# A change to a kernel

A Trainium2 kernel in raw Bass. Each change is traced through the code before it is run; then its result is given, and at the end why.

## The inputs

From the reference program:

~~~python
D_MODEL = 1024
BATCH = 1
SEQ = 512
DEPTH = 1
CHUNK = 64
POOL_WIDTH = 1024
POOL_WINDOWS = (2, 4, 8, 16)
POOL_GROUPS = len(POOL_WINDOWS)
POOL_GROUP_WIDTH = POOL_WIDTH // POOL_GROUPS
HGRN_WIDTH = 1024
HGRN_EXPAND = 128
HGRN_HEADS = HGRN_WIDTH // HGRN_EXPAND
HGRN_HEAD_V = HGRN_WIDTH // HGRN_HEADS
MIX_WIDTH = POOL_WIDTH + HGRN_WIDTH
IN_WIDTH = 2 * POOL_WIDTH + 4 * HGRN_WIDTH
EPS = 1e-6
GRID_W = 64
CTX_LEN = 256
D_MIX = D_MODEL
C_CONV = D_MIX // 2
CONV_K = 31
N_HEADS = 8
QK_NOPE = 64
QK_ROPE = 32
V_DIM = 64
Q_LORA = 384
KV_LORA = 256
D_FF = 2816
FFN_K = 3
Q_BLOCK = 128
ROPE_THETA = 10000.0
LN_EPS = 1e-5
ALPHA = (2 * DEPTH) ** 0.25
BETA = (8 * DEPTH) ** -0.25
D_IN = 2 * C_CONV + Q_LORA + KV_LORA + QK_ROPE
SOFTMAX_SCALE = (QK_NOPE + QK_ROPE) ** -0.5
_drawn_inputs = setup_inputs
def setup_inputs(seed=0):
    out = dict(first_inputs(seed))
    for name, value in second_inputs(seed + 1).items():
        if name != "x":
            out[name + "_2"] = value
    return out
def setup_inputs(seed=0):
    import zlib
    import numpy as np
    out = dict(_drawn_inputs(seed))
    spreads = {}
    factors = {'ada_b': 4.357,
     'pool_scale': 5.366,
     'hgrn_norm_w': 4.186,
     'norm_post_w': 3.524,
     'ctx_2': 7.958,
     'b_ada_2': 3.485,
     'conv_dw_b_2': 8.0,
     'conv_ln_g_2': 7.4,
     'conv_ln_b_2': 40.026,
     'q_norm_g_2': 8.0,
     'kv_norm_g_2': 8.0,
     'b_o_2': 5.389,
     'ln1_b_2': 2.683,
     'ffn_dw_b_2': 8.0,
     'b_down_2': 5.698,
     'ln2_b_2': 2.823}
    for name, (base, spread) in spreads.items():
        noise = np.random.default_rng([zlib.crc32(name.encode()), seed]).standard_normal(out[name].shape)
        drawn = base * np.exp(spread * noise) if base else spread * noise
        out[name] = __import__('jax').numpy.asarray(drawn.astype(out[name].dtype))
    for name, factor in factors.items():
        out[name] = (out[name] * factor).astype(out[name].dtype)
    return out
~~~

## The kernel

This version passes the check below. Parts that the changes do not touch are left out, as marked.

~~~python
import numpy as np
from contextlib import ExitStack
import concourse.bass as bass
from concourse import mybir
F32 = mybir.dt.float32
F32R = mybir.dt.float32r
U8 = mybir.dt.uint8
ALU = mybir.AluOpType
ACTF = mybir.ActivationFunctionType
AX = mybir.AxisListType
MUL, ADD, SUB = ALU.mult, ALU.add, ALU.subtract
S = 512
# ... lines 13 to 25 left out
def stream_layout():
# ... lines 27 to 59 left out
    def rows(name, *tiles):
        w(*[(name, 0, r0, 2, [(c, 512)]) for r0, c in tiles])
# ... lines 62 to 94 left out
    tiles = [(2 * q, c) for c in (0, 512) for q in range(11)]
    for n in range(0, 22, 2):
        rows("w_down_2", *tiles[n:n + 2])
# ... lines 98 to 178 left out
class Banks:
# ... lines 180 to 184 left out
    def take(self, name, at=None):
        i = self.n % len(self.bufs) if at is None else at
        self.n = i + 1
        self.was[name], self.held[i], self.no[name] = self.held[i], name, i
        return self.bufs[i]
# ... lines 190 to 208 left out
NRAW, NW = 3, 4
# ... lines 210 to 276 left out
def build_in(nc, ctx, A, out, consts, masks):
# ... lines 278 to 443 left out
    def halves_of(l, *tiles):
        return [z.rearrange("p (n b) -> p n b", b=1 << l) for z in tiles]
# ... lines 446 to 569 left out
        for nb in range(4, 32):
# ... lines 571 to 637 left out
    def act_prog(e):
        a = Eng(e)
        def split(nb):
            if nb >= len(BLOCKS):
                return
            n, at, size = BLOCKS[nb]
            a.wait_ge(raw_sem(n), n)
            if nb >= NW:
                a.wait_ge(S_.p_blk, nb - NW)
            lo_ = 512 if nb < NW else 0
            a.copy(WH[nb % NW][:, lo_:size], raw_of(n)[:, at + lo_:at + size]).then_inc(S_.a_w, nb)
# ... lines 649 to 676 left out
            elif step == 16:
                a.wait_ge(S_.g_s, ("pow", h))
                a.wait_ge(S_.v_h, ("h", 3))
                for j in range(4):
                    op = a.act(XT[:, h, js(j)], aux.of(("o", h))[:, js(j)], ACTF.Identity, scale=sct(h % 2)[:, 4 + j:5 + j])
                op.then_inc(S_.a_ax, ("o", h))
        def recur(nb):
            for t in range(4):
                for h, step in heads_at(nb, t):
                    hgrn(h, step)
        def gates(h):
            Vb, Kb, Bb, Qb, Gb = head_bufs(h)
            a.act(Kb, main.of(("z", h, 1)), ACTF.Sigmoid).then_inc(S_.a_ev, ("z", h, 1))
            a.wait_ge(S_.v_s, "lb")
            a.wait_ge(S_.a_ev, ("z", h, 1))
            a.act(Bb, Kb, ACTF.Identity, bias=LB[:, h:h + 1], scale=OML[:, h:h + 1])
            a.act(Kb, Kb, ACTF.Identity, bias=OML[:, h:h + 1], scale=LT[:, h:h + 1]).then_inc(S_.a_s, ("k", h))
        def head(h, b):
            Vb, Kb, Bb, Qb, Gb = head_bufs(h)
            z = main.of(("z", h, b))
            a.wait_ge(S_.p_blk, 4 * h + b)
            if h > 1:
                a.wait_ge(S_.p_sm, ("qs", h - 2))
            if b == 0:
                a.copy(Vb, z).then_inc(S_.a_ev, ("z", h, b))
            elif b == 1:
                gates(h)
            elif b == 2:
                a.copy(Qb, z).then_inc(S_.a_ev, ("z", h, b))
            else:
                if h > 1:
                    a.wait_ge(S_.v_ax, ("dg", h - 2))
                a.act(Gb, z, ACTF.Silu).then_inc(S_.a_ev, ("z", h, b))
        a.dma(CR2[0:1, :], A["rows"][0:1, 0:D]).then_inc(S_.c, "c", by=16)
        a.dma(PC[:, :], A["params"][:, :]).then_inc(S_.par, "par", by=16)
        a.dma(IDN[:, :], consts[:, 0:128]).then_inc(S_.idn, "idn", by=16)
        a.wait_ge(S_.g_s, "npow")
        a.act(NM[:, 9:10], NPOW[:, 0:1], ACTF.Silu)
        def x_squares(i):
            a.wait_ge(S_.x[i // 2], "x")
            a.act(NORM2[i // 2], XLT[:, i, :], ACTF.Square, scale=2.0 ** -5, acc=sct(0)[:, i:i + 1]).then_inc(S_.a_s, ("xsq", i))
        x_squares(0)
        for c in range(2):
            a.wait_ge(S_.p_sm, ("c", c))
            op = a.act(ROW["c"][:, 512 * c:512 * c + 512], main.of(("z", 0, 2 + c)), ACTF.Silu)
        op.then_inc(S_.a_s, "c")
        x_squares(2)
        a.wait_ge(S_.v_s, "lt")
        a.act(LT, LT, ACTF.Exp).then_inc(S_.a_s, "lt")
        for i in range(4):
            a.wait_ge(S_.g_s, "xd")
            a.wait_ge(S_.v_s, ("xsq", 3))
            a.act(XLT[:, i, :], XLT[:, i, :], ACTF.Identity, scale=sct(0)[:, 4 + i:5 + i]).then_inc(S_.a_s, ("xs", i))
        def modulated(k):
            a.wait_ge(S_.p_sm, ("xh", k))
            a.wait_ge(S_.v_s, ("a1", k))
            a.act(U[k], aux.of(("xh", k)), ACTF.Identity, bias=M1[:, k:k + 1], scale=A1[:, k:k + 1]).then_inc(S_.a_ax, ("xh", k))
        def h_high(k):
            a.wait_ge(S_.a_ax, ("xh", k))
            a.copy(HH[:, k, :], U[k]).then_inc(S_.a_h, ("h", k))
        modulated(0)
        modulated(1)
        split(0)
        split(1)
        h_high(0)
        h_high(1)
        split(2)
        split(3)
        modulated(2)
        h_high(2)
        a.act(NM[:, 10:11], NPOW[:, 0:1], ACTF.Sigmoid)
        modulated(3)
        h_high(3)
        modulated(4)
        h_high(4)
        modulated(5)
        h_high(5)
        a.dma(MK[:, :], masks[:, :]).then_inc(S_.msk, by=16)
        a.dma(FAC[:, :], consts[:, 640:704]).then_inc(S_.msk, "m", by=16)
        modulated(6)
# ... lines 757 to 767 stand in the diff
        a.copy(head_bufs(0)[4], main.of(("z", 0, 3))).then_inc(S_.a_ev, ("z", 0, 3))
        split(NW + 1)
        split(NW + 2)
        split(NW + 3)
        for step in range(-8, 0):
            hgrn(0, step)
        for h in range(1, 8):
            for b in range(4):
                recur(4 * h + b)
                if h == 1 and b == 0:
                    a.wait_ge(S_.a_ev, ("z", 0, 3))
                    a.act(head_bufs(0)[4], head_bufs(0)[4], ACTF.Silu).then_inc(S_.a_s, "g0")
                    split(4 + NW)
                    split(5 + NW)
                    a.wait_ge(S_.crow, "cr")
                    a.act(ROW["cc"], ROW["cc"], ACTF.Silu)
                    a.act(ROW["c2"], ROW["c2"], ACTF.Silu).then_inc(S_.a_s, "c2")
                    a.wait_ge(S_.p_blk, 4)
                else:
                    if b == 0:
                        head(h - 1, 3)
                    if 4 * h + b == 5:
                        a.wait_ge(S_.p_blk, 5)
                    else:
                        after(4 * h + b)
                if b < 3:
                    head(h, b)
        def mix(kk, src, name, gate=None):
            a.wait_ge(*name)
            if gate:
                a.wait_ge(*gate)
            a.copy(mix_at(kk)[0], src).then_inc(S_.a_h, ("mix", kk))
        def tail(p, m):
            a.wait_ge(S_.v_s, ("pd", p, m))
            if p < 3:
                a.wait_ge(S_.p_blk, {2: 40, 1: 46, 0: 52}[p])
            src = UP[1 + p % 2]
            a.copy(DH[:, m, :], src[:, 16:]).then_inc(S_.a_h, ("d", p, m))
        def pool_gate(p, m, nb):
            after(nb)
            if p == 3:
                a.wait_ge(S_.p_sm, ("qs", 6))
            elif p < 2:
                a.wait_ge(S_.v_h, ("mix", 2 * (p + 2) + 1))
            a.act(GPS[p % 2][:, m, :], main.of(("gp", p, m)), ACTF.Silu).then_inc(S_.a_ev, ("gp", p, m))
        def pool_u(p, m, nb):
            after(nb)
            if m or p < 3:
                was = (p, 0) if m else (p + 1, 1)
                a.wait_ge(S_.v_s, ("pd",) + was)
            else:
                a.wait_ge(S_.p_sm, ("kt", 7))
            a.copy(UP[0][:, 16:], main.of(("u", p, m))).then_inc(S_.a_ev, ("u", p, m))
        def pool_mix(p, m, nb):
            kk = 2 * p + m
            mix(kk, GPS[p % 2][:, m, :], (S_.v_ev if p else S_.v_ax, ("pm", p, m)), None if kk >= 2 else (S_.p_blk, 53))
            split(nb + NW)
        for h in range(2):
            mix(8 + h, XT[:, h, :], (S_.v_ax, ("dg", h)))
        for m in range(2):
            recur(32 + m)
            if m == 0:
                head(7, 3)
            pool_gate(3, m, 32 + m)
        for m in range(2):
            recur(34 + m)
            if m:
                tail(3, 0)
            pool_u(3, m, 34 + m)
        for p, nb in ((2, 36), (1, 42), (0, 48)):
            recur(nb)
            pool_gate(p, 0, nb)
            tail(p + 1, 1)
            recur(nb + 1)
            pool_gate(p, 1, nb + 1)
            pool_u(p, 0, nb + 2)
            for m in range(2):
                pool_mix(p + 1, m, nb + 3 + m)
            tail(p, 0)
            pool_u(p, 1, nb + 5)
# ... lines 848 to 881 left out
        for nb in range(B_OUT, B_OUT + 14):
# ... lines 883 to 1168 left out
        for nb in range(B_O + 1, B_O + 4):
# ... lines 1170 to 1208 left out
        for nb in range(B_DOWN, len(BLOCKS) - NW):
# ... lines 1210 to 1214 left out
            r_square("f", i, 1)
        for c in range(2):
            cs = slice(512 + 256 * c, 768 + 256 * c)
            a.wait_ge(S_.v_st, ("f", "r3", c))
            a.wait_ge(S_.a_st)
            a.act(YG[3][:, 0:256], XLT[:, 3, cs], ACTF.Square, scale=2.0 ** -5, acc=LAST[:, 4 + c:5 + c]).then_inc(S_.a_st, ("f", "q3", c))
    def dve_prog(e):
        v = Eng(e)
        def split(nb):
            if nb >= len(BLOCKS):
                return
            n, at, size = BLOCKS[nb]
            v.wait_ge(S_.a_w, nb)
            i, lo_ = nb % NW, 512 if nb < NW else 0
            v.tt(WL[i][:, lo_:size], raw_of(n)[:, at + lo_:at + size], WH[i][:, lo_:size].bitcast(F32), SUB).then_inc(S_.v_w, nb)
        def after(nb):
            split(nb + NW)
            v.wait_ge(S_.p_blk, nb)
        def dot(n, i, vec):
            _, name, j0, step = LAY[n]
            j = j0 + i * step
            w = raw_of(n)[:, D * i:D * i + D]
            dst, bias = (M1, "ada_b") if name == "ada_w" else (MC if vec == "cc" else M2, "b_ada_2")
            v.wait_ge(raw_sem(n), n)
            v.wait_ge(S_.a_s, "c" if vec == "c" else "c2")
            if vec == "cc":
                v.wait_ge(S_.v_ada)
            last = (i, vec) == dots_of(n)[-1]
            v.put(lambda e: e.tensor_tensor_reduce(
                out=PROD if vec == "cc" else w, in0=w, in1=ROW[vec], scale=1.0, scalar=col(bias, j), op0=MUL, op1=ADD,
                accum_out=dst[:, j:j + 1])).then_inc(S_.v_ada, (name, j, vec), *[("item", n)] * last)
        def dots(nb, t):
            for what in DOTS.get((nb, t), ()):
                dot(*what)
        def diag(dst, cols, n, name):
            for j in range(n):
                op = v.ts(dst[:, js(j)], IDN[:, :], cols[:, j:j + 1], None, MUL)
            op.then_inc(S_.v_s, ("diag", name))
        def lo(dst, src, hi, ready, name):
            v.wait_ge(S_.a_h, ready)
            v.tt(dst, src, hi.bitcast(F32), SUB).then_inc(S_.v_h, name)
        def x_squares(i):
            v.wait_ge(S_.x[i // 2], "x")
            v.dot(NORM2[2], XLT[:, i, :], XLT[:, i, :], MUL, sct(0)[:, i:i + 1], scale=1.0 / D).then_inc(S_.v_s, ("xsq", i))
        x_squares(1)
        v.wait_ge(S_.par, "par")
        hlb = col("hgrn_lower_bounds", 0, 8)
        v.tt(LT, hlb, hlb, SUB).then_inc(S_.v_s, "lt")
        v.wait_ge(S_.v_s, ("xsq", 1))
        x_squares(3)
        v.wait_ge(S_.a_s, ("xsq", 2))
        v.wait_ge(S_.v_s, ("xsq", 3))
        v.ts(sct(0)[:, 8:12], sct(0)[:, 0:4], EPS1, None, ADD).then_inc(S_.v_s, "xv")
        def first_dots(k):
            for i, vec in dots_of(FIRST_ADA[k]):
                dot(FIRST_ADA[k], i, vec)
            v.wait_ge(S_.v_ada, ("ada_w", k, "c"))
            v.stt(A1[:, k:k + 1], M1[:, 8 + k:9 + k], 1.0, col("norm_pre_w", k), ADD, MUL).then_inc(S_.v_s, ("a1", k))
        def h_low_first(*ks):
            for k in ks:
                lo(HL[:, k, :], U[k], HH[:, k, :], ("h", k), ("h", k))
        first_dots(0)
        first_dots(1)
        v.wait_ge(S_.a_s, "lt")
        v.recip(OML, LT).then_inc(S_.v_s)
        v.wait_ge(S_.v_s)
        v.tt(LT, LT, OML, MUL).then_inc(S_.v_s)
        v.wait_ge(S_.v_s)
        v.tt(LB, LT, LT, SUB).then_inc(S_.v_s)
        v.wait_ge(S_.v_s)
        v.ts(LT, LB, 1.0, None, SUB)
        v.ts(OML, LB, -1.0, 1.0, MUL, ADD).then_inc(S_.v_s, "lb")
        split(0)
        split(1)
        first_dots(2)
        split(2)
        split(3)
        for k in (3, 4, 5):
            first_dots(k)
        h_low_first(4)
# ... lines 1295 to 1301 stand in the diff
            def up(l):
                half, blk = 1 << (l - 2), 1 << (l - 1)
                Kv, Qv = halves_of(l - 1, Kb, Qm)
                f = pairs_of(h, l - 1)
                n = 512 // blk
                if l == 2:
                    v.wait_ge(S_.p_sm, ("sc", h, 0))
                else:
                    v.wait_ge(S_.g_s, ("tot", h, l - 1))
                    v.wait_ge(S_.v_s, ("uq", h, l - 1))
                v.wait_ge(S_.a_s, ("xk", h, l - 1))
                v.tt(Kv[:, :, 0:half], Kv[:, :, 0:half], f[:, :, 1:2].broadcast_to([128, n, half]), MUL).then_inc(S_.v_s, ("uk", h, l))
                v.wait_ge(S_.a_s, ("xq", h, l - 1))
                v.tt(Qv[:, :, half:blk], Qv[:, :, half:blk], f[:, :, 0:1].broadcast_to([128, n, half]), MUL)\
                    .then_inc(S_.v_s, ("uq", h, l))
            def sc(l):
                half, blk = (0, 128) if l == 0 else (1 << (l - 1), 1 << l)
                o = AT[:, :].rearrange("p (j n b) -> p j n b", n=128 // blk, b=blk)[:, :, :, half:blk]
                at = 256 * (1 - l % 2)
                bk = aux.of(("sc", h, PIECE[l]))
                d = (bk if l == 0 else bk[:, at:at + 256]).rearrange("p (j n b) -> p j n b", j=4, b=blk - half)
                m = MKv[:, l, :].rearrange("p (j n b) -> p j n b", j=1, b=blk)[:, :, :, half:blk]\
                    .broadcast_to([128, 4, 128 // blk, blk - half])
                v.wait_ge(S_.p_sm, ("sc", h, PIECE[l]))
                if l == 0:
                    v.wait_ge(S_.g_s, ("at0", h))
                    v.wait_ge(S_.msk, "m")
                else:
                    v.wait_ge(S_.v_ax, ("in", h, l - 1))
                v.where(o, m, d).then_inc(S_.v_ax, ("in", h, l), *[("sc", h, PIECE[l])] * (l % 2 == 0))
            if step == -3:
                v.wait_ge(S_.a_s, ("k", h))
                v.wait_ge(S_.a_ev, ("z", h, 2))
                if h == 0:
                    v.wait_ge(S_.v_h, ("h", 3))
                if h > 1:
                    v.wait_ge(S_.p_sm, ("qs", h - 2))
                v.tt(Qm, Qb, Bb, MUL).then_inc(S_.v_s, ("uq", h, 1))
            if -2 <= step < 4:
                up(step + 4)
            if step == 3:
                up(8)
            if step == -1:
                sc(0)
            elif step == 6:
                for l in range(1, 7):
                    sc(l)
                v.wait_ge(S_.p_sm, ("sc", h, 4))
                v.wait_ge(S_.v_ax, ("in", h, 6))
                for odd in range(2):
                    op = v.cp(AT[0:64, :].rearrange("p (j n) -> p j n", n=128)[:, odd:4:2, 64:128],
                              main.of(("s7", h))[64 * odd:64 * odd + 64, 0:128].rearrange("p (j n) -> p j n", n=64))
                op.then_inc(S_.v_ev, ("s7", h))
            elif step == 10:
                v.wait_ge(S_.p_sm, ("kv", h))
                if h:
                    v.wait_ge(S_.p_sm, ("qs", h - 1))
                for c in range(3):
                    kv = aux.of(("kv", h))[:, js(c)]
                    if c == 0:
                        op = v.cp(SS[:, 0, :], kv)
                    else:
                        v.wait_ge(S_.v_s)
                        op = v.stt(SS[:, c, :], SS[:, c - 1, :], totals(h, 8)[:, c:c + 1], kv, MUL, ADD)
                    op.then_inc(S_.v_s, *[("ss", h), ("kv", h)] * (c == 2))
            elif step == 15:
                v.wait_ge(S_.a_s, ("osq", h))
                v.ts(sct(h % 2)[:, 0:4], sct(h % 2)[:, 8:12], 1.0 / 128, EPS1, MUL, ADD).then_inc(S_.v_s, ("st", h))
            elif step == 19:
                v.wait_ge(S_.p_sm, ("dg", h))
                v.wait_ge(*((S_.a_ev, ("z", h, 3)) if h else (S_.a_s, "g0")))
# ... lines 1373 to 1379 stand in the diff
        for n in (1, 2, 3):
            split(NW + n)
        for step in range(-8, 0):
            hgrn(0, step)
        for h in range(1, 8):
            for b in range(4):
                nb = 4 * h + b
                for t in range(4):
                    for h2, step in heads_at(nb, t):
                        hgrn(h2, step)
                    dots(nb, t)
                after(nb)
        def mix_low(kk, src):
            lo(mix_at(kk)[1], src, mix_at(kk)[0], ("mix", kk), ("mix", kk))
        def tail(p, m):
            src, wd = UP[1 + p % 2], 2 << p
            v.wait_ge(S_.g_s, ("us", p, m))
            v.tt(src[:, 16:16 + wd], src[:, 16:16 + wd], FAC[:, 16 * p:16 * p + wd], MUL).then_inc(S_.v_s)
            v.wait_ge(S_.v_s)
            v.stt(src[:, 16:], src[:, 16:], 1.0 / wd, UP[0][:, 16:], MUL, SUB).then_inc(S_.v_s, ("pd", p, m))
            lo(DL[:, m, :], src[:, 16:], DH[:, m, :], ("d", p, m), ("d", p, m))
        def pool_mix(p, m, nb):
            v.wait_ge(S_.p_blk, nb)
            kk = 2 * p + m
            x = GPS[p % 2][:, m, :]
            v.wait_ge(S_.a_ev, ("gp", p, m))
            bks, sem = (main, S_.v_ev) if p else (aux, S_.v_ax)
            v.stt(x, bks.of(("pm", p, m)), col("pool_scale", kk), x, MUL, MUL).then_inc(sem, ("pm", p, m))
            mix_low(kk, x)
            split(nb + NW)
        def with_dots(nb):
            for t in range(4):
                for h, step in heads_at(nb, t) if nb < B_OUT else ():
                    hgrn(h, step)
                dots(nb, t)
        v.wait_ge(S_.v_ada, ("ada_w", 23, "c"))
        v.tt(G1, M1[:, 16:24], col("norm_post_w", 0, 8), MUL).then_inc(S_.v_s, "g1")
        for h in range(2):
            mix_low(8 + h, XT[:, h, :])
        for nb in range(32, 36):
            with_dots(nb)
            if nb == 35:
                tail(3, 0)
            split(nb + NW)
        for p, nb in ((2, 36), (1, 42), (0, 48)):
            with_dots(nb)
            split(nb + NW)
            tail(p + 1, 1)
            with_dots(nb + 1)
            split(nb + 1 + NW)
            with_dots(nb + 2)
            split(nb + 2 + NW)
            for m in range(2):
                pool_mix(p + 1, m, nb + 3 + m)
            with_dots(nb + 5)
            tail(p, 0)
            split(nb + 5 + NW)
        for h in range(2, 8):
            mix_low(8 + h, XT[:, h, :])
        def tile_done(name, i, h, first, second):
            if h and i < 3:
                v.wait_ge(S_.p_sm, (name, i))
            else:
                v.wait_ge(S_.p_blk, second if h else first)
        def gated(i, h):
            hs, col_ = slice(512 * h, 512 * h + 512), slice(4 * h + i, 4 * h + i + 1)
            tile_done("y", i, h, B_OUT + 9, B_OUT + 17)
            if i == 0 and h == 0:
                v.wait_ge(S_.row, "g1")
                v.wait_ge(S_.p_sm, ("qs", 7))
                v.wait_ge(S_.v_s, ("ss", 7))
                v.wait_ge(S_.v_h, ("mix", 15))
                for n in range(2):
                    v.wait_ge(S_.x[2 + n], "x2")
            v.dot(XLT[:, i, hs], y_bank(i, h), G1R[h], MUL, FGY[:, col_]).then_inc(S_.v_st, ("gy", i, h))
            v.wait_ge(S_.v_st, ("gy", i, h))
            v.dot(E0[:, :], XLT[:, i, hs], XT2[:, i, hs], MUL, FXG[:, col_], scale=1.0 / D).then_inc(S_.v_st, ("xg", i, h))
        for nb in range(B_OUT, B_OUT + 14):
            if nb in (B_OUT + 4, B_OUT + 5):
                pool_mix(0, nb - B_OUT - 4, nb)
# ... lines 1460 to 1781 left out
        for nb in range(B_O + 1, B_O + 4):
# ... lines 1783 to 1865 left out
        for nb in range(B_DOWN, len(BLOCKS) - NW):
# ... lines 1867 to 1889 left out
    def pe_prog(e):
        pe = Eng(e)
        def take(name, at=None):
            bk = main.take(name, at)
            if main.before(name) is not None:
                pe.wait_ge(EV, main.before(name))
            return bk
        def take_aux(name, at=None):
            bk = aux.take(name, at)
# ... lines 1899 to 1906 left out
        def spread(name, src, n, ready, bk=None):
            bk = take_aux(name) if bk is None else bk
            pe.wait_ge(S_.v_s, ("diag", ready))
            pe.mm(bk[:, 0:128 * n], ONES[:, :], src[:, 0:128 * n], True, True).then_inc(S_.p_sm, name)
        def tiles(bk, nb, xh, xl, ks, nk, tick=None, first=True, last=True, ready=None, sem=None, w=128, part=None,
                  order=None):
            wh, wl = WH[nb % NW], WL[nb % NW]
            pe.wait_ge(S_.v_w, nb)
            for i, k in enumerate(order or range(nk)):
                if ready:
                    pe.wait_ge(sem or S_.v_h, ready(k))
                op = pe.mm3(bk, wh[:, k * w:(k + 1) * w], wl[:, k * w:(k + 1) * w], xh(k), xl(k),
                            first and i == 0, last and i == nk - 1)
                if i == nk - 1:
                    if part is None:
                        op.then_inc(S_.p_blk, nb)
                    elif part:
                        op.then_inc(S_.p_sm, part)
                if tick and k in ks:
                    tick(ks.index(k))
            return op
        def hh(k):
            return HH[:, k, :]
        def hl(k):
            return HL[:, k, :]
        TK = (1, 3, 5, 7)
# ... lines 1933 to 1942 left out
        zs = [take(("z", 0, b)) for b in range(4)]
# ... lines 1944 to 1952 left out
        def first_high(b, k):
            pe.wait_ge(S_.v_w, b)
            pe.wait_ge(S_.a_h, ("h", k))
            pe.mm(zs[b], WH[b][:, js(k)], hh(k), False, False)
            pe.mm(zs[b], WL[b][:, js(k)], hh(k), False, False)
        def first_low(b, k):
            pe.wait_ge(S_.v_h, ("h", k))
            return pe.mm(zs[b], WH[b][:, js(k)], hl(k), False, k == 7)
# ... lines 1961 to 1984 left out
            for b in range(4):
                first_low(b, k)
        for bs in ((1, 0), (2, 3)):
            for b in bs:
                first_high(b, 7)
            for b in bs:
                first_low(b, 7).then_inc(S_.p_blk, b)
        def hgrn(h, step):
            Vb, Kb, Bb, Qb, Gb = head_bufs(h)
            def sc(bk, l, at, n):
                half, blk = (0, 64) if l == 0 else (1 << (l - 1), 1 << l)
                k, q = (Kb, Qb) if l == 0 else (EW[l - 1], EW[l - 1])
                for c in range(8):
                    cs, rs = slice(64 * c, 64 * c + 64), slice(64 * (c % 2), 64 * (c % 2) + 64)
                    op = pe.mm(bk[rs, at + n * c:at + n * c + n], k[:, cs],
                               q[:, cs].rearrange("p (n b) -> p n b", b=blk)[:, :, half:blk], True, True)
                return op
            def turned_v(h):
                bk = take_aux(("vt", h), 3 if h else 2)
                pe.wait_ge(S_.a_ev, ("z", h, 0))
                for j in range(4):
                    op = pe.tr(bk[:, js(j)], head_bufs(h)[0][:, js(j)], IDN[:, :])
                op.then_inc(S_.p_sm, ("vt", h))
            if step == -7 and h == 0:
                turned_v(0)
            elif step == -3:
                bk = take_aux(("sc", h, 0), 3)
                pe.wait_ge(S_.a_s, ("k", h))
                pe.wait_ge(S_.a_ev, ("z", h, 2))
                sc(bk, 0, 0, 64).then_inc(S_.p_sm, ("sc", h, 0))
            elif step == 5:
                for l in (1, 3, 5):
                    bk = take_aux(("sc", h, PIECE[l]), PIECE[l])
                    pe.wait_ge(S_.a_s, ("xq", h, l + 1))
                    sc(bk, l, 0, 32)
                    sc(bk, l + 1, 256, 32).then_inc(S_.p_sm, ("sc", h, PIECE[l]))
                bk = take(("s7", h), 3)
                pe.wait_ge(S_.a_s, ("xq", h, 7))
                for j in range(4):
                    op = pe.mm(bk[64 * (j % 2):64 * (j % 2) + 64, 64 * (j // 2):64 * (j // 2) + 64], EW[6][:, 128 * j:128 * j + 64],
                               EW[6][:, 128 * j + 64:128 * j + 128], True, True)
                op.then_inc(S_.p_sm, ("sc", h, 4))
                bk = take_aux(("kt", h), 0)
                pe.wait_ge(S_.v_s, ("uk", h, 8))
                for j in range(4):
                    op = pe.tr(bk[:, js(j)], Kb[:, js(j)], IDN[:, :])
                op.then_inc(S_.p_sm, ("kt", h))
            elif step == 9:
                if h < 7:
                    turned_v(h + 1)
                bk = take_aux(("o", h), 0)
                pe.wait_ge(S_.a_ax, ("vt", h))
                pe.wait_ge(S_.v_ax, ("in", h, 6))
                pe.wait_ge(S_.v_ev, ("s7", h))
                for j in range(4):
                    pe.mm(bk[:, js(j)], AT[:, js(j)], Vb[:, js(j)], j == 0, False, True)
                kv = take_aux(("kv", h), 1)
                pe.wait_ge(S_.a_ax, ("kt", h))
                for j in range(3):
                    op = pe.mm(kv[:, js(j)], KDT[:, js(j)], Vb[:, js(j)], True, True)
                op.then_inc(S_.p_sm, ("kv", h))
            elif step == 13:
                bk = aux.of(("o", h))
                pe.wait_ge(S_.v_s, ("ss", h))
                for j in range(1, 4):
                    op = pe.mm(bk[:, js(j)], QM[h % 2][:, js(j)], SS[:, j - 1, :], False, j == 3, True)
                op.then_inc(S_.p_sm, ("qs", h))
            elif step == 18:
                bk = take_aux(("dg", h), 0)
                pe.wait_ge(S_.a_ax, ("o", h))
                for j in range(4):
                    op = pe.tr(bk[:, js(j)], XT[:, h, js(j)], IDN[:, :])
                op.then_inc(S_.p_sm, ("dg", h))
        for h in range(1, 8):
            for b in range(4):
                nb = 4 * h + b
                def tick(t):
                    if nb == 4 and t == 0:
                        hgrn(0, -7)
                    if nb == 4 and t == 1:
# ... lines 2065 to 2071 stand in the diff
        def pool_tiles(name, nb):
            def tick(t):
                for h, step in heads_at(nb, t):
                    hgrn(h, step)
            tiles(take(name, (nb - 4) % 3 if nb < 38 else None), nb, hh, hl, TK, 8, tick)
        for m in range(2):
            pool_tiles(("gp", 3, m), 32 + m)
        for m in range(2):
            pool_tiles(("u", 3, m), 34 + m)
        for p, nb in ((2, 36), (1, 42), (0, 48)):
            for m in range(2):
                pool_tiles(("gp", p, m), nb + m)
            pool_tiles(("u", p, 0), nb + 2)
            for m in range(2):
                pool_mix(p + 1, m, nb + 3 + m)
            pool_tiles(("u", p, 1), nb + 5)
        def rows(bks, nb, xs, first, last, which=range(4), done=True):
            wh, wl = WH[nb % NW], WL[nb % NW]
            pe.wait_ge(S_.v_w, nb)
            for q, (xh, xl, ready) in enumerate(xs):
                cs = slice(512 * q, 512 * q + 512)
                pe.wait_ge(*ready)
                for i in which:
                    op = pe.mm3(bks[i], xh[:, js(i)], xl[:, js(i)], wh[:, cs], wl[:, cs], first and q == 0, last and q == 1)
            if done:
                op.then_inc(S_.p_blk, nb)
            return op
        def by_token(bks, blocks, name, turn=None):
            for i in range(4):
                for nb, xs in blocks:
                    if turn and i == 3 and nb == blocks[-1][0]:
                        turn()
                    op = rows(bks, nb, xs, False, nb == blocks[-1][0], (i,), i == 3)
                if i < 3:
                    op.then_inc(S_.p_sm, (name, i))
        def mixes(k):
            return [(*mix_at(kk % 16), (S_.v_h, ("mix", kk % 16))) for kk in (k, k + 1)]
        def turned(name, *cols):
            for n, z in enumerate(cols):
                op = pe.tr(aux.of(name)[0:8, js(n)], z, IDN[:, :])
            op.then_inc(S_.p_sm, name)
        ys = [take(("y", i, 0)) for i in range(3)] + [take_aux(("y", 3, 0))]
        at = aux.no[("y", 3, 0)]
        for n, k in enumerate((4, 6, 8, 2, 10, 12, 14, 0)):
            if n == 4:
                for m in range(2):
                    pool_mix(0, m, B_OUT + 4 + m)
            rows(ys, B_OUT + n + 2 * (n >= 4), mixes(k), n == 0, n == 7)
            if n == 0:
                take_aux("g1t")
                pe.wait_ge(S_.v_s, "g1")
                turned("g1t", G1)
        ys = [take(("y", 0, 1))] + [take_aux(("y", i, 1), (at + 4 - i) % 4) for i in (1, 2, 3)]
        for n in range(4):
            if n == 3:
                for q in range(4):
                    name = "hct", q
                    bk = take(name) if q < 3 else take_aux(name, at)
                    pe.wait_ge(S_.a_s, "xcn")
                    for k in (2 * q, 2 * q + 1):
                        for i in range(2):
                            op = pe.tr(bk[:, 256 * (k % 2) + 128 * i:256 * (k % 2) + 128 * i + 128], XC[:, i, js(k)], IDN[:, :])
                    op.then_inc(S_.p_sm, name)
            rows(ys, B_OUT + 10 + n, mixes(2 + 2 * n), n == 0, False)
        by_token(ys, [(B_OUT + 14 + n, mixes(k)) for n, k in enumerate((10, 12, 14, 0))], "y")
        def turn_tiles(stage, c, src, ready, banks):
            for q, at in banks.items():
                name = stage + "t", q, c
                bk = take(name) if at is None else take_aux(name, at)
                for k in (2 * q, 2 * q + 1):
                    for n in range(2):
                        i = 2 * c + n
                        pe.wait_ge(S_.v_s, (ready, i))
                        op = pe.tr(bk[:, 256 * (k % 2) + 128 * n:256 * (k % 2) + 128 * n + 128], src[:, i, js(k)], IDN[:, :])
                op.then_inc(S_.p_sm, (stage + "t", q, c))
        def halves(first, names, stage, turn):
            bks = [take(name) for name in names]
            for c in range(2):
                cs = slice(256 * c, 256 * c + 256)
                for k in range(8):
# ... lines 2152 to 2167 left out
        bk = take("kvc")
        for m in range(2):
            if m:
                turn_tiles("h2", 0, XLT, "x1", {3: ybk[0]})
            tiles(bk[:, NCTX * m:NCTX * m + NCTX], 74 + m, hch, hcl, (), 8, ready=lambda k: ("hc", k), part="kvc" if m else False)
        halves(72, [("u2", 0, 0), ("u2", 0, 1), ("kv", 0)], "h2",
               lambda: turn_tiles("h2", 1, XLT, "x1", {0: ybk[2], 1: at, 2: ybk[1], 3: ybk[0]}))
        tiles(take(("kv", 1)), 75, hh, hl, (), 8)
        tiles(take(("kr", 0)), 76, hh, hl, (), 8, part=False)
        tiles(take(("kr", 1))[:, 0:NCTX], 76, hch, hcl, (), 8)
# ... lines 2178 to 2181 left out
        def tick(k):
# ... lines 2183 to 2188 left out
        tiles(take(("cq", 0)), 77, hh, hl, range(8), 8, tick)
        spread(("rkd", 1), OT, 2, ("rkd", 1))
        for m in (1, 2):
            tiles(take(("cq", m)), 77 + m, hh, hl, (), 8)
        def tick(k):
# ... lines 2194 to 2197 left out
        tiles(take(("u2", 1, 0)), 80, hh, hl, range(8), 8, tick)
        tiles(take(("u2", 1, 1)), 81, hh, hl, range(8), 8, lambda k: spread("rqd", DG, 4, "rqd") if k == 3 else None)
        for nb in range(82, 86):
            tiles(take(("u2", (nb - 78) // 2, nb % 2)), nb, hh, hl, (), 8)
        def query(h, at=None):
            tiles(take(("q", h), at), QUERY_BLOCK[h], lambda k: CH[:, k, :], lambda k: CL[:, k, :], (), 3,
                  ready=lambda k: ("cq", k))
        def keys(p, at=(None, None)):
            for part, (lo_, hi) in enumerate(((NCTX, NKEY), (0, NCTX))):
                pe.wait_ge(S_.v_h, ("ck", 1, 1))
                tiles(take(("k", p, part), at[part])[:, 0:hi - lo_], KEY_BLOCK[p], lambda k: CKH[:, k, lo_:hi],
                      lambda k: CKL[:, k, lo_:hi], (), 2, part=None if part else False)
        def value_tiles(g, q, at=None):
            nb = VALUE_BLOCK[g]
            wh, wl = WH[nb % NW], WL[nb % NW]
            bk = take(("v", g, q), at)
# ... lines 2214 to 2231 left out
        def scores(h, t):
            bk = take(("s", h, t), t % 2)
# ... lines 2234 to 2309 left out
        ys = [take(("oy", i, 0), i) for i in range(4)]
# ... lines 2311 to 2330 left out
        for i in range(3, 44):
            tiles(take(("up", i // 2, i % 2)), B_UP + i, hh, hl, (), 8)
# ... lines 2333 to 2337 left out
        ys = [take(("fy", i, 1)) for i in range(4)]
        half = [ys[3], None]
        def last_rows(nb, xs, c, first, last):
            wh, wl = WH[nb % NW], WL[nb % NW]
            for q, (xh, xl, ready) in enumerate(xs):
                pe.wait_ge(*ready)
# ... lines 2344 to 2456 left out
~~~

## The check

Each version is built for the chip and then run in the instruction-level simulator with its race detector on. The run must end, and the outputs must be finite and agree with the reference within bounds. A version can fail by a data race, a semaphore race, a deadlock, NaN or inf, wrong values, a read of memory that it has not written, or a refusal by the build. The simulator fills memory that was never written with NaN and refuses most reads of bytes that still belong to an earlier tile. The race detector takes semaphore waits and drains, with what follows from them, as order. Queue order serves between TensorE's matmuls and transposes, except in the row-tile case below; on another engine it does not order a compute instruction's write after an earlier compute instruction's read, whatever the distance. It also counts as data races, when nothing orders them, two engines on one PSUM bank and 32-partition quadrant, reads included; two matmuls from different row tiles of one tiling mode into one bank and quadrant; and two Pool instructions in which different Q7 cores both read or both write the same 16 partitions, the cores being counted from each operand's start partition. A wait on an engine's compute instruction covers its earlier compute instructions. Most reads of SBUF or PSUM bytes last written under another tensor's name are refused, padding included.

## Change 1, to the kernel above

~~~diff
--- before.py
+++ after.py
@@ -757,11 +757,11 @@
         h_high(6)
         modulated(7)
         h_high(7)
+        split(NW)
+        head(0, 0)
         a.wait_ge(S_.v_h, ("h", 3))
         a.dma(ROW["cc"], A["rows"][:, D:2 * D]).then_inc(S_.crow, by=16)
         a.dma(ROW["c2"], A["rows"][:, 2 * D:3 * D]).then_inc(S_.crow, "cr", by=16)
-        head(0, 0)
-        split(NW)
         head(0, 1)
         head(0, 2)
         a.wait_ge(S_.p_blk, 3)
@@ -1295,7 +1295,9 @@
         first_dots(6)
         h_low_first(5)
         first_dots(7)
-        h_low_first(6, 7, 0, 1, 2, 3)
+        h_low_first(6, 7, 0, 1)
+        split(NW)
+        h_low_first(2, 3)
         def hgrn(h, step):
             Vb, Kb, Bb, Qb, Gb = head_bufs(h)
             Qm = QM[h % 2]
@@ -1373,7 +1375,6 @@
                 v.stt(XT[:, h, :], aux.of(("dg", h)), col("hgrn_norm_w"), Gb, MUL, MUL)\
                     .then_inc(S_.v_ax, ("dg", h))
         first = LATER_ADA[0]
-        split(NW)
         dot(first, 0, "c")
         dot(first, 1, "c")
         v.wait_ge(S_.msk, "m")
@@ -2065,7 +2066,11 @@
                         hgrn(0, -3)
                     for h2, step in heads_at(nb, t):
                         hgrn(h2, step)
-                tiles(take(("z", h, b), (nb - 4) % 3), nb, hh, hl, TK, 8, tick)
+                if nb == 4:
+                    tiles(take(("z", h, b), 0), nb, hh, hl, (5, 7, 1, 3), 8, tick, ready=lambda k: ("h", k),
+                          order=(4, 5, 6, 7, 0, 1, 2, 3))
+                else:
+                    tiles(take(("z", h, b), (nb - 4) % 3), nb, hh, hl, TK, 8, tick)
         def pool_mix(p, m, nb):
             tiles(take(("pm", p, m)) if p else take_aux(("pm", p, m)), nb, lambda k: DH[:, k, :], lambda k: DL[:, k, :], (), 2,
                   ready=lambda k: ("d", p, k))
~~~

### Trace

1. Hunks in order.
- ACT: `split(NW)` and `head(0, 0)` move ahead of `a.wait_ge(S_.v_h, ("h", 3))` and the two ROW DMAs, and their mutual order flips. They touch WH[0], Vb of head 0, a_w and a_ev.
- DVE: `h_low_first(6, 7, 0, 1, 2, 3)` is cut after 1, with `split(NW)` (WL[0], v_w) in the gap.
- DVE: the old `split(NW)` before `dot(first, 0, "c")` goes.
- PE: block 4 gets order 4,5,6,7,0,1,2,3, ticks on (5,7,1,3) and v_h waits per k. Its bank index is the literal 0.

2. Does DVE's earlier split close a cycle? DVE waits a_w for block 4. ACT's split(4) waits `S_.p_blk, nb - NW`, block 0. PE signals that at `first_low(b, 7).then_inc(S_.p_blk, b)`. If block 0 needed lows 2 or 3, DVE would owe them behind the split and everything would stop. For nb < NW both splits use `lo_ = 512`, so WH[0..3] and WL[0..3] get only columns 512 up, which is k = 4..7. `first_high` reads `WH[b][:, js(k)]` with start False, so another product opened the bank for k = 0..3. The printed splits support first_high and first_low for k = 4..7 only. Lows 4..7 stand before the split on DVE. The loop head of the k list is left out, but the printed writes of WH and WL leave no operand for low 2 or 3. No cycle there.

3. Does block 4's raw load wait on something DVE now does later? The removed split stood before both dots of `LATER_ADA[0]`, and the new one does too. Only lows 2 and 3 fall behind it, and they read U and HH and release no raw slot. ACT reaches its split after h_high(7), and all modulated(k) depend on first_dots(k), already issued by DVE. The chain ends.

4. PE block 4, by hand. i=0,k=4 has start True. k=5 gives ks.index 0, so hgrn(0,-7). k=7 gives index 1, hgrn(0,-3). k=1 gives 2 and k=3 gives 3. Ticks fire as t=0,1,2,3, the old sequence. i=7,k=3 carries stop and p_blk 4. Each weight slice and hh(k), hl(k) use the same k, so the sum keeps its terms.

5. Can the tick at k=7 hang with k=0..3 still to come? hgrn(0,-3) waits a_s ("k",0) and a_ev ("z",0,2). ACT reaches them after `a.wait_ge(S_.v_h, ("h", 3))`. DVE produces that after split(4), needing only a_w 4, issued by ACT before its wait. None of these wants p_blk 4. hgrn(0,-7) wants a_ev ("z",0,0), which ACT now gives even earlier.

6. Is HL read too early? v_w for block 4 formerly implied all lows; now it implies lows up to 1. The gap is k=2 and 3, and `ready=lambda k: ("h", k)` waits on S_.v_h, the default sem. `lo` itself waits a_h for HH[k], so that wait also covers HH. Block 5 passes no ready, but PE has already waited for ("h",3).

7. Overwrite of WH[0] and WL[0]: ACT's write waits p_blk 0, after PE's last use. `WL` follows a_w 4, issued after that p_blk wait. Covered for PE. Does U lie in the first 512 columns of these buffers? ACT writes columns 0:512 for block 4 before lows 2 and 3 have read U[2], U[3]. The allocation lines are left out, and the absence of columns 0:512 in the first splits is already explained by step 2. No printed line puts U there.

8. head(0,0) loses the v_h wait. It reads z(0,0) after p_blk 0 and writes Vb. If Vb shared bytes with U[2] or U[3], DVE's `lo` would race. The buffers that printed lines guard by ("h",3) are the ROW DMAs, head(0,1) onward and DVE's `Qm`; the first two stay behind ACT's wait and Qm keeps its own. Vb's place is left out, so nothing printed makes it a conflict.

9. Counts: on a_w, a_ev, v_w and v_h each semaphore's increments keep their order, since the moved items cross none on the same one. Bank 0 equals (4 - 4) % 3, so the evacuation wait of `take` is unchanged. Operands and engines are unchanged too.

10. Weighing: the cycle suspicion closes by `lo_ = 512`. The riskiest new access is PE's read of HL[2] and HL[3], closed by the per-k v_h wait. Unseen aliasing of U with Vb or WH[0]/WL[0] remains as a possible race. The forecast is a pass.

Verdict before the run: it passes the check (chance of passing: 73 in 100).

### Result

The version passed the check. It also gave the right result on a Trainium2 chip.

## Why change 1 passed

A near version deadlocked:

~~~text
DeadlockException: Deadlock detected!
simulate(): machine quiescent with 20 timeline(s) still parked — deadlock:
  core 0 I-2579: parked on SemWait { wait: SyncWait { sync_type: semaphore, id: 125, ant_name: Some("a_ev"), wait_mode: sem_ge_imm, wait_value: Some(1), wait_reg: None }, receive_overhead_ns: 12 }
  core 0 I-325: parked on SemWait { wait: SyncWait { sync_type: semaphore, id: 132, ant_name: Some("a_s"), wait_mode: sem_ge_imm, wait_value: Some(9), wait_reg: None }, receive_overhead_ns: 35 }
  core 0 I-724: parked on SemWait { wait: SyncWait { sync_type: semaphore, id: 130, ant_name: Some("v_h"), wait_mode: sem_ge_imm, wait_value: Some(8), wait_reg: None }, receive_overhead_ns: 4 }
[cut]
~~~

From that version to this one:

~~~diff
--- before.py
+++ after.py
@@ -758,9 +758,9 @@
         modulated(7)
         h_high(7)
+        split(NW)
+        head(0, 0)
         a.wait_ge(S_.v_h, ("h", 3))
         a.dma(ROW["cc"], A["rows"][:, D:2 * D]).then_inc(S_.crow, by=16)
         a.dma(ROW["c2"], A["rows"][:, 2 * D:3 * D]).then_inc(S_.crow, "cr", by=16)
-        split(NW)
-        head(0, 0)
         head(0, 1)
         head(0, 2)
~~~

DVE now issues `split(NW)` between lows 0, 1 and lows 2, 3, and that split waits `v.wait_ge(S_.a_w, nb)` for block 4. ACT must therefore issue its own `split(NW)` before `a.wait_ge(S_.v_h, ("h", 3))`. The passing version does. ACT's split waits only for raw data and `S_.p_blk` 0, and needs neither low 2 nor low 3.

The near version had ACT's split and `head(0, 0)` behind that wait. ACT waited for ("h", 3), DVE owed it behind its split, and that split waited for ACT. The order 4, 5, 6, 7, 0, 1, 2, 3 makes ("h", 3) the eighth low, which fits I-724 parked on `v_h` at 8, likely ACT.

I-2579, parked on `a_ev` at 1, is likely PE at `take(("z", h, b), 0)`. It needs bank 0 evacuated by `head(0, 0)`, whose increment on `a_ev` is the first that ACT's printed program reaches. The printed message does not show DVE's `a_w` wait, and does not place I-325.

PE's reads of HL[2] and HL[3], no longer implied by `v_w` of block 4, are held by `ready=lambda k: ("h", k)`.

The rule comes from the code: in-order waits on two queues must not form a circle.

The trace in hindsight. The forecast was right. Step 5 decided it: split(4) is "issued by ACT before its wait", which is the edge the near version lacks. Step 6 rightly closes the HL reads.

Step 8 is false in "The buffers that printed lines guard by ("h",3) are the ROW DMAs, head(0,1) onward and DVE's `Qm`": the write of XT at step 16 of ACT's `hgrn` is guarded by it too.

Steps 2, 7 and 8 rested in part on left-out lines: the start of PE's k loop, and the places of U and Vb. The passing run shows no cycle through block 0. Its race detector reported no conflict from overlap of U with Vb or WH[0]. The chip's right result alone would not exclude such a race.

To carry over. When one engine's wait on a producer is moved ahead of work that a second engine still needs, check that the producer stands before every wait in its own queue on that later work, and that each read formerly covered by the old order has its own wait.
